# A change to a kernel

A Trainium2 kernel in raw Bass. Each change is traced through the code before it is run; then its result is given, and at the end why.

## The inputs

From the reference program:

~~~python
D_MODEL = 1024
BATCH = 1
SEQ = 512
DEPTH = 2
DEC_BATCH = 8
DEC_SEQ = 8
PAST_LEN = 256
PAGE_SIZE = 128
H_A = 4
DK_A = 64
DV_A = 2 * DK_A
H_B = 4
G_B = 2
R_B = H_B // G_B
DH_B = 128
CMP_LEN = 32
CMP_STRIDE = 16
SEL_BLOCK = 64
TOP_N = 16
WINDOW = 512
H_C = 4
DK_C = D_MODEL // 2 // H_C
DV_C = D_MODEL // H_C
GATE_RANK = 16
GATE_TAU = 16.0
GLA_CHUNK = 64
D_FF = 4 * D_MODEL
ROPE_THETA = 10000.0
Q_BLOCK = 128
EPS = 1e-6
N_EVEN = (DEPTH + 1) // 2
N_ODD = DEPTH // 2
EVEN_SIZES = [H_A * 2 * DK_A, H_A * 2 * DK_A, H_A * DV_A, H_B * DH_B] + [G_B * DH_B] * 6 + [H_B * 3]
EVEN_IN = sum(EVEN_SIZES)
EVEN_MIX = H_A * DV_A + H_B * DH_B
ODD_SIZES = [H_C * DK_C, H_C * DK_C, H_C * DV_C, H_C * DV_C, GATE_RANK]
ODD_IN = sum(ODD_SIZES)
kernel_name = "hybrid_diffattn_nsa_gla_adaln_step"
~~~

The reference program's inputs, by name, type and shape:

~~~text
x_prompt: float32 [1, 512, 1024]
x_sample: float32 [8, 8, 1024]
c_prompt: float32 [1, 1024]
c_sample: float32 [8, 1024]
cache_diff_k: float32 [1, 20, 128, 4, 2, 64]
cache_diff_v: float32 [1, 20, 128, 4, 128]
cache_cmp_kv: float32 [1, 20, 128, 2, 2, 128]
cache_sel_kv: float32 [1, 20, 128, 2, 2, 128]
state_win_kv: float32 [1, 8, 256, 2, 2, 128]
state_gla: float32 [1, 8, 4, 128, 256]
page_table: int32 [8, 2]
norm1_w: float32 [2, 1024]
norm2_w: float32 [2, 1024]
ada_w: float32 [2, 1024, 6144]
ada_b: float32 [2, 6144]
even_w_in: float32 [1, 1024, 3596]
even_w_out: float32 [1, 1024, 1024]
diff_lambda_w: float32 [1, 4, 64]
diff_subln_w: float32 [1, 128]
cmp_pe: float32 [1, 2, 32, 128]
cmp_w1: float32 [1, 2, 4096, 128]
cmp_w2: float32 [1, 2, 128, 128]
gla_w_in: float32 [1, 1024, 3088]
gla_w_gate: float32 [1, 16, 512]
gla_b_gate: float32 [1, 512]
gla_norm_w: float32 [1, 256]
gla_w_out: float32 [1, 1024, 1024]
mlp_w1: float32 [2, 1024, 4096]
mlp_w2: float32 [2, 4096, 1024]
final_norm_w: float32 [1024]
~~~

## The kernel

This version passes the check below. Parts that the changes do not touch are left out, as marked.

~~~python
from contextlib import ExitStack
import math
import numpy as np
import concourse.bass as bass
from concourse import mybir
P = 128
D = 1024
KC = D // P
SEQ = 512
NS, DS = 8, 8
TS = NS * DS
T = SEQ + TS
NT = SEQ // P
# ... lines 14 to 19 left out
HC, DKC, DVC = 4, 128, 256
RANK, TAU, GCH = 16, 16.0, 64
SUB = 16
NCH = SEQ // GCH
# ... lines 24 to 38 left out
def shape_constants():
    cols, at = {}, 0
    parts = []
    def put(name, a):
        nonlocal at
        a = np.asarray(a, np.float32).reshape(P, -1)
        cols[name] = (at, a.shape[1])
# ... lines 46 to 61 left out
    rows = np.arange(P) // (2 * DS)
    put("smask", np.where(np.arange(NS * NB_S)[None, :] // NB_S == rows[:, None], 0.0, NEG))
    j, i = np.arange(P)[:, None], np.arange(GCH)[None, :]
    put("tri", (j % GCH <= i).astype(np.float32))
    put("stri", ((j // DS == i // DS) & (j <= i) & (j < TS)).astype(np.float32))
    keep = np.ones(T)
    keep[0:SEQ:GCH] = 0
# ... lines 69 to 78 left out
    return np.ascontiguousarray(f32), np.ascontiguousarray(bf), cols
def decoder_program(nc, a, out, const_cols):
    ctx = ExitStack()
    with ctx, nc.allow_non_contiguous_dma(reason="small vectors, gate columns"):
        def sb(name, shape, dt=F32):
            return ctx.enter_context(nc.sbuf_tensor(name, shape, dt))
        def sem(name):
            return ctx.enter_context(nc.semaphore(name))
        ARENA = 21536
        ps = ctx.enter_context(nc.psum_tensor("ps", [P, 8, 512], F32))
# ... lines 89 to 92 left out
        with ExitStack() as first:
            wring, hbuf, xbuf, arena = [first.enter_context(nc.sbuf_tensor(name, shape, F32)) for name, shape in shapes]
# ... lines 95 to 123 left out
        QT = T // 4
# ... lines 125 to 156 left out
        rows = h_flat[:, NT * D:NT * D + 3 * P].rearrange("p (a b) -> p a b", a=3)
# ... lines 158 to 215 left out
        gv = cg(NT + 1, D)
# ... lines 217 to 221 left out
        go = arena[:, 0:2 * HC * T].rearrange("p (e h t) -> p e h t", e=2, h=HC)
# ... lines 223 to 225 left out
        gqd = cg(NCH, 3 * SUB)
        gqe = cg(2, T)
        gatt = cg(2, 5, GCH)
        gkdm = cg(NS, P)
        gebl = cg(2, NCH + NS)
        s0 = gscr[:, 0:4096].rearrange("p (r n e) -> p r n e", r=2, n=NS)
        fin = Carve(0)(NT + 1, D)
        sp_ = gscr[:, 4096:5120].rearrange("p (r e) -> p r e", r=4)
        gkdT = gscr[:, 5120:6400].rearrange("p (r t d) -> p r t d", r=2, t=NT + 1)
        kp_at = [6400 + NCH * SUB * i * (i + 1) // 2 for i in range(5)]
        gkp = [gscr[:, kp_at[i]:kp_at[i + 1]].rearrange("p (c j) -> p c j", c=NCH) for i in range(4)]
# ... lines 237 to 257 left out
        halves = [slice(0, HALF), slice(HALF, T)]
# ... lines 259 to 364 left out
        kv_loaded = [sem(f"kv_loaded{i}") for i in range(4)]
        gl_mm = sem("gl_mm")
        gl_kept = sem("gl_kept")
        gz_mm = sem("gz_mm")
        gz_abs = sem("gz_abs")
        gz_ln = sem("gz_ln")
        b_ready = sem("b_ready")
        gin_mm = sem("gin_mm")
        gin_kept = sem("gin_kept")
        r_mm = sem("r_mm")
        r_kept = sem("r_kept")
        r_exp = sem("r_exp")
        r_ready = sem("r_ready")
        eb_ready = sem("eb_ready")
        gsub_ready = sem("gsub_ready")
        ex_ready = sem("ex_ready")
        prep_ready = sem("prep_ready")
        kd_turned = sem("kd_turned")
        kd_kept = sem("kd_kept")
# ... lines 384 to 390 stand in the diff
        go_mm = sem("go_mm")
        os_mm = sem("os_mm")
        go_kept = sem("go_kept")
        gs_stored = sem("gs_stored")
        wg_loaded = sem("wg_loaded")
        fin_mm = sem("fin_mm")
        fin_kept = sem("fin_kept")
        s0_loaded = [sem(f"s0_loaded{i}") for i in range(2)]
        s0_stored = [sem(f"s0_stored{i}") for i in range(2)]
        fin_stored = sem("fin_stored")
        dve_chain = sem("dve_chain")
        act_chain = sem("act_chain")
        W_ADA0, W_IN, W_CMP, W_OUT = 0, 4, 18, 20
        W_MLP0 = W_OUT + 4
        W_GIN, W_GOUT = W_MLP0 + MLP_UNITS + 2, W_MLP0 + MLP_UNITS + 20
        W_R = tuple(W_GIN + n for n in (10, 11, 14, 15))
        W_MLP1 = W_GOUT + 4
        left_out = tuple(W_GIN + n for n in (-2, -1, 8, 9, 12, 13, 16, 17))
        assert W_MLP0 % WSLOTS == 0 and W_MLP1 % WSLOTS == 0
# ... lines 410 to 422 left out
        QA, KA, VA, QB, CKV, SKV, WKV = range(7)
# ... lines 424 to 460 left out
            place = kvb[v % KV_PLACES]
            return place[:, 2 * (s // 2) + pg, s % 2 * P:(s % 2 + 1) * P] if v % 2 else place[:, pg, s * P:(s + 1) * P]
        def cached_values(v, s, pg):
            if v % 2:
                return kvb[v % KV_PLACES][:, 2 * (s // 2) + pg, (2 + s % 2) * P:(3 + s % 2) * P]
            return kvb[v % KV_PLACES][:, 2 + pg, s * P:(s + 1) * P]
        def new_values(v, s):
            if v % 2:
                return (vw if s // 2 else vs)[0:TS, NT, s % 2 * P:(s % 2 + 1) * P]
            return va[0:TS, NT, s * P:(s + 1) * P]
        def page_columns(q):
            at = 16 * (8 * (q // 4) + 2 * (q % 4))
            return cxs[:, :, at:at + 32].rearrange("p r i -> p i r")
        def page_blocks(c):
            return ps[:, page_bank(c), :].rearrange("p (i r) -> p i r", r=CS)
        def page_bank(c):
            return (2, 3, 5, 1)[c % 4]
        V_STORES = 2 * (NT + 1) + NT + NS
# ... lines 479 to 484 stand in the diff
            return 2 * (gin_order.index((kind, n)) % 3)
        def gin_released(eng, kind, n):
            at = gin_order.index((kind, n))
            if at >= 3:
                was, m = gin_order[at - 3]
                if was == "u":
                    eng.wait_ge(gin_kept, m + 1)
                elif was == "z":
                    eng.wait_ge(gz_abs, m + 1)
                else:
                    eng.wait_ge(gl_kept, 1)
        def norm_steps(idx, k):
            return (KC + 1) * idx + 1 + k + 1
        def mlp_unit_used(layer, u):
            q, j = divmod(u, 8)
            return (up_mm if j < 4 else down_mm), 32 * layer + QUARTER * q + 2 * (j % 4 + 1)
        def used_up(n):
            if n < W_IN:
# ... lines 503 to 522 left out
        def _(sp):
# ... lines 524 to 529 left out
            small = [
                (rows[V1_N1:V1_N1 + 16, 0, :], a["norm1_w"].rearrange("l (k p) -> (l k) p", p=P)),
                (rows[V1_N2:V1_N2 + 16, 0, :], a["norm2_w"].rearrange("l (k p) -> (l k) p", p=P)),
                (rows[V1_ADAB:P, 0, :], a["ada_b"].rearrange("l (m p) -> (l m) p", p=P)),
                (rows[V2_FIN:V2_FIN + KC, 1, :], a["final_norm_w"].rearrange("(k p) -> k p", p=P)),
                (rows[V2_SUB:V2_SUB + 1, 1, :], a["diff_subln_w"]),
                (rows[V2_GLAN:V2_GLAN + 2, 1, :], a["gla_norm_w"].rearrange("o (k p) -> (o k) p", p=P)),
                (rows[V2_BG:V2_BG + HC, 1, :], a["gla_b_gate"].rearrange("o (k p) -> (o k) p", p=P)),
                (rows[V2_C:V2_C + KC, 1, :], a["c_prompt"].rearrange("b (k p) -> (b k) p", p=P)),
                (rows[V2_C + KC:V2_ROWS, 1, :], a["c_sample"].rearrange("b (k p) -> (b k) p", p=P)),
                (rows[0:2 * CL, 2, :], a["cmp_pe"].rearrange("o v l d -> (o v l) d")),
# ... lines 541 to 545 left out
            def load(n, src, k=KC, cols=None):
                if n >= WSLOTS:
                    sp.wait_ge(*used_up(n - WSLOTS))
                dst = slot(n, k) if cols is None else slot(n, k)[:, :, 0:cols]
                sp.dma_start(dst, src).then_inc(w_ready[n % WSLOTS], 16)
            def by_columns(w):
                v = w.rearrange("(k p) c -> p k c", p=P)
                return lambda n, cols=512: v[:, :, n * cols:(n + 1) * cols]
# ... lines 554 to 593 left out
            def load_mlp(base, layer):
                w1 = a["mlp_w1"][layer].rearrange("(k p) c -> p k c", p=P)
                w2 = a["mlp_w2"][layer].rearrange("(k p) c -> p k c", p=P)
                for u in range(MLP_UNITS):
                    q, j = divmod(u, 8)
                    cols = slice(j % 4 * 256, (j % 4 + 1) * 256)
                    src = w2[:, q * KC:(q + 1) * KC, cols] if j >= 4 else w1[:, :, q * D:(q + 1) * D][:, :, cols]
# ... lines 601 to 641 left out
        def _(pool):
# ... lines 643 to 666 left out
            kv = {CKV: (out[4].rearrange("e b t v g d -> (e b t) (v g d)"), out[10].rearrange("e n t v g d -> (e n t) (v g d)")),
# ... lines 668 to 670 left out
            for u, (j, t) in enumerate(pj_units):
# ... lines 672 to 681 left out
                elif j == CKV:
                    pool.dma_start(kv_out(*kv[j], t), tok[0:M, r % 3, :]).then_inc(tok_stored[r % 3], 16)
                elif j in (SKV, WKV):
# ... lines 685 to 690 left out
                    else:
                        o = kv_out(*kv[j], t)
# ... lines 693 to 726 left out
            for h in range(HC):
                pool.wait_ge(s_ready, NCH * (h + 1))
                pool.dma_start(out[7][0, 0, h], sp_[:, 0, :]).then_inc(gs_stored, 16)
                pool.wait_ge(st_kept, 8 * (h + 1))
# ... lines 731 to 741 left out
        def _(pe):
# ... lines 743 to 755 left out
            pe.transpose(ps[:, 0, 0:P], rows[:, 0, :], ident[:, :])
            pe.transpose(ps[:, 0, P:P + V2_ROWS], rows[0:V2_ROWS, 1, :], ident[0:V2_ROWS, 0:V2_ROWS])
            pe.transpose(ps[:, 0, 256:256 + 2 * CL], rows[0:2 * CL, 2, :], ident[0:2 * CL, 0:2 * CL]).then_inc(small_turned, 1)
            def ada_multiply(x, w):
                if x:
                    pe.wait_ge(ada_rows, x)
                for k in range(KC):
                    rows_k = slice(32 * (k % 4), 32 * (k % 4) + 9)
# ... lines 764 to 815 left out
            def norm_spreads(idx):
                pe.wait_ge(norm_rec, idx + 1)
                for q in range(4):
                    pick = ident[:, 32 * q:32 * q + 1].to_broadcast([P, P])
                    lo, hi = q * QT, min((q + 1) * QT, SEQ)
                    mm = pe.matmul(ps[:, 4, lo:hi], pick, rstd[:, 0:hi - lo], start=True, stop=True)
                    if q == 3:
                        mm = pe.matmul(ps[:, 5, 0:TS], pick, rstd[:, hi - lo:QT], start=True, stop=True)
# ... lines 824 to 935 left out
            def p_scores(v):
# ... lines 937 to 940 left out
                if h < HA:
                    lo = slice(64 * b, 64 * b + 64)
                    q, keys = qaT[lo, h, t * P:(t + 1) * P], kaT[lo, h, 0:W]
# ... lines 944 to 1074 left out
            def head_spreads(layer, h):
# ... lines 1076 to 1078 left out
                for q in range(4):
                    pick = ident[:, 32 * q + h:32 * q + h + 1].to_broadcast([P, P])
                    lo, hi = q * QT, min((q + 1) * QT, SEQ)
                    mm = pe.matmul(head_spread[:, lo:hi], pick, head_rate[:, 0:hi - lo], start=True, stop=True)
                    if q == 3:
                        mm = pe.matmul(head_spread[:, SEQ:T], pick, head_rate[:, hi - lo:QT], start=True, stop=True)
                mm.then_inc(hn_spread, 1)
            def out_projection(layer):
# ... lines 1087 to 1092 left out
                for m, k in order:
# ... lines 1094 to 1109 left out
                    hi, lo = w_hi[:, k, m % 2 * P:(m % 2 + 1) * P], w_lo[:, k, m % 2 * P:(m % 2 + 1) * P]
                    first, last = k == come[0], k == come[-1]
                    for i, cols in enumerate(halves):
                        bank = ps[:, 2 * (m % 4) + i, 0:HALF]
                        pe.matmul(bank, hi, h_hi[:, k, cols], start=first, stop=False)
                        pe.matmul(bank, hi, hT_r[:, k, cols], start=False, stop=False)
                    for i, cols in enumerate(halves):
                        mm = pe.matmul(ps[:, 2 * (m % 4) + i, 0:HALF], lo, h_hi[:, k, cols], start=False, stop=last)
# ... lines 1118 to 1120 left out
            def mlp(layer):
                with pe.Fori(0, 4) as q:
                    for j in range(8):
# ... lines 1124 to 1126 left out
                        for group in ([(0, 1)] if j == 0 else [(2 * j,), (2 * j + 1,)]):
# ... lines 1128 to 1134 left out
                            for k in range(KC):
# ... lines 1136 to 1139 left out
                                for g in group:
                                    c = g % 2
                                    banks = [ps[:, 2 * (g % 4) + i, 0:HALF] for i in range(2)]
                                    hi, lo = w_hi[:, k, c * P:(c + 1) * P], w_lo[:, k, c * P:(c + 1) * P]
                                    for bank, cols in zip(banks, halves):
                                        pe.matmul(bank, hi, x_hi[:, k, cols], start=k == 0, stop=False)
                                        pe.matmul(bank, hi, x_lo[:, k, cols], start=False, stop=False)
                                    for bank, cols in zip(banks, halves):
                                        mm = pe.matmul(bank, lo, x_hi[:, k, cols], start=False, stop=k == KC - 1)
# ... lines 1149 to 1157 left out
            def feature_tiles(tiles, split=None):
                for k in range(KC):
                    if split is not None:
                        pe.wait_ge(h_split, split + k + 2)
                    for pair, hi, lo, done in tiles:
                        for i, cols in enumerate(halves):
                            pe.matmul(ps[:, pair + i, 0:HALF], hi(k), xT_r[:, k, cols], start=k == 0, stop=False)
                            pe.matmul(ps[:, pair + i, 0:HALF], hi(k), hT_r[:, k, cols], start=False, stop=False)
                        for i, cols in enumerate(halves):
                            mm = pe.matmul(ps[:, pair + i, 0:HALF], lo(k), xT_r[:, k, cols], start=False, stop=k == KC - 1)
# ... lines 1168 to 1172 left out
            def weight_tile(u, c):
                _, w_hi, w_lo = unit(W_GIN + gin_unit[u])
                cols = slice(c % 2 * P, (c % 2 + 1) * P)
                return gin_pair("u", u), lambda k: w_hi[:, k, cols], lambda k: w_lo[:, k, cols], gin_mm
            pe.wait_ge(wg_loaded, 16)
            pe.wait_ge(ada_zero, 2)
            for at, (what, u) in enumerate(gin_order):
# ... lines 1180 to 1182 left out
                if what == "z":
                    pe.wait_ge(gl_kept, 1)
                    for i, cols in enumerate(halves):
                        mm = pe.matmul(ps[:, gin_pair("z", u) + i, 0:HALF], wg[0:RANK, u * P:(u + 1) * P], glT[0:RANK, cols], start=True, stop=True)
                    mm.then_inc(gz_mm, 1)
                    continue
                kind, c, t = gin[u]
                n = gin_unit[u]
                if u < QK:
                    pe.wait_ge(w_split, S_GIN + n + 1)
                elif t == 0:
                    pe.wait_ge(w_split, S_GIN + n + 2)
                if kind == "v":
                    token_tile([ps[:, gin_pair("u", u), :]], [(None, t)], W_GIN + n)
                elif u == 0:
                    feature_tiles([decay_tile(), weight_tile(u, c)], H_GIN + 1)
                else:
                    feature_tiles([weight_tile(u, c)])
                if u <= LATE[1]:
                    ada_late(1, u)
            def g_prepare(h):
                pe.wait_ge(prep_ready, h + 1)
                if h == 0:
                    pe.wait_ge(gin_kept, len(gin))
# ... lines 1207 to 1218 stand in the diff
                pe.matmul(ps[0:TS, 0, 4 * GCH:5 * GCH], gkp_s, gqe[:, h % 2, SEQ:T], start=True, stop=True).then_inc(att_mm, 1)
            def r_half(i):
                c, part = divmod(i, 2)
                if i % 4 == 0:
                    pe.wait_ge(w_split, S_GIN + 8 + c // 2 + 1)
                pe.wait_ge(r_kept, i) if i else pe.wait_ge(ada_kept, 2 * ADA)
                _, w_hi, w_lo = unit(W_R[c // 2])
                wide = slice(c % 2 * P, (c % 2 + 1) * P)
                for k in range(KC):
                    pe.matmul(ps[:, 7, 0:HALF], w_hi[:, k, wide], xT_r[:, k, halves[part]], start=k == 0, stop=False)
                    pe.matmul(ps[:, 7, 0:HALF], w_hi[:, k, wide], hT_r[:, k, halves[part]], start=False, stop=False)
                    mm = pe.matmul(ps[:, 7, 0:HALF], w_lo[:, k, wide], xT_r[:, k, halves[part]], start=False, stop=k == KC - 1)
                mm.then_inc(r_mm, 1)
            def g_states(h, p):
                x = 8 * h + p
                if x >= 2:
# ... lines 1235 to 1262 stand in the diff
                if h:
# ... lines 1264 to 1292 stand in the diff
                    for n in range(NS):
                        mm = pe.matmul(o[:, DS * n:DS * n + DS], s0[:, h % 2, n, e * P:(e + 1) * P],
# ... lines 1295 to 1301 stand in the diff
                g_prompt(h)
                if h + 1 < HC:
                    g_prepare(h + 1)
                    r_half(R_FIRST[h + 1] - 1)
                g_samples(h)
            pe.wait_ge(st_kept, 8 * HC)
            out_projection(1)
            norm_sums(3)
            norm_spreads(3)
            mlp(1)
            norm_sums(4)
            norm_spreads(4)
            for t in range(NT + 1):
                M = rows_of(t)
                for half in range(2):
                    c = 2 * t + half
                    if c >= 4:
                        pe.wait_ge(fin_kept, c - 3)
                    for w in range(4):
# ... lines 1321 to 1328 left out
        def _(act):
# ... lines 1330 to 1336 left out
            def h_round(idx, term, dst):
                for k in range(KC):
                    act.wait_ge(norm_x, norm_steps(idx, k) if k else (KC + 1) * idx + 1)
                    act.activation(dst[:, k, 0:SEQ], hT[:, k, 0:SEQ], ACT.Identity, bias=mod[:, term * KC + k, 0:1]).then_inc(h_high, 1)
                    if k == 0:
                        act.wait_ge(norm_x, (KC + 1) * idx + 2)
                        act.activation(dst[:, :, SEQ:T], hT[:, :, SEQ:T], ACT.Copy).then_inc(h_high, 1)
            def ada_keep(x):
# ... lines 1345 to 1347 left out
                act.activation(ada_row(x), ps[:, 6, 128:384], ACT.Copy).then_inc(ada_rows, 1)
            def keep_pages(v):
                if v == 1:
                    act.wait_ge(cmp_mm, 1)
                for q in range(0, 8, 2):
                    c = 8 * v + q
                    act.wait_ge(ctok_turned, c + 1)
                    act.activation(page_columns(q), page_blocks(c), ACT.Copy).then_inc(cxs_act, 1)
# ... lines 1356 to 1369 left out
            def round_unit(n, k=KC):
                raw, high, _ = unit(n, k)
                act.wait_ge(w_ready[n % WSLOTS], fills(n))
                act.activation(high, raw, ACT.Copy).then_inc(w_high, 1)
            def round_h(dst, chunks):
                for k in chunks:
                    act.activation(dst[:, k, :], hT[:, k, :], ACT.Copy).then_inc(h_high, 1)
            def modulate_first():
                for k in range(KC):
# ... lines 1379 to 1381 left out
                    if k == 1:
                        act.wait_ge(norm_x, KC + 1)
                        act.wait_ge(x_spilled, 16)
                        act.activation(xT_r[:, :, SEQ:T], hT[:, :, SEQ:T], ACT.Copy).then_inc(h_high, 1)
                    if k:
                        act.wait_ge(h_prompt, k)
                        act.activation(xT_r[:, k - 1, 0:SEQ], hT[:, k - 1, 0:SEQ], ACT.Copy).then_inc(h_high, 1)
                act.wait_ge(h_prompt, KC)
                act.activation(xT_r[:, KC - 1, 0:SEQ], hT[:, KC - 1, 0:SEQ], ACT.Copy).then_inc(h_high, 1)
# ... lines 1391 to 1397 left out
            act.activation(gwin_r[:, :, 0:12], gwin[:, :, :], ACT.Copy).then_inc(gate_exp, 1)
            for n in range(2, 4):
                round_unit(W_IN + n, 4)
            def keep_turn(u):
# ... lines 1402 to 1409 left out
                if (j, t) == (QA, NT):
                    act.wait_ge(scratch_zero, 2)
                    for m in range(2):
                        src = bank[64 * m:64 * m + 64, 0:4 * M].rearrange("p (h n s) -> p h n s", h=HA, n=NS)
                        for h in range(HA):
                            ins = act.activation(qAs[64 * m:64 * m + 64, :, h, DS * m:DS * m + DS], src[:, h], ACT.Copy, scale=DKA ** -0.5)
                elif (j, t) == (QB, NT):
                    for h in range(HB):
                        ins = act.activation(qBs[:, h // 2, :, DS * (h % 2):DS * (h % 2) + DS],
                                             bank[:, h * TS:(h + 1) * TS].rearrange("p (n s) -> p n s", n=NS), ACT.Copy, scale=DHB ** -0.5)
                elif j == QA:
                    ins = act.activation(qaT[:, :, t * P:(t + 1) * P], blocks, ACT.Copy, scale=DKA ** -0.5)
                elif j == QB:
                    ins = act.activation(qbT[:, :, t * P:(t + 1) * P], blocks, ACT.Copy, scale=DHB ** -0.5)
                elif j == KA:
                    ins = act.activation(kaT[:, :, t * P:t * P + M], blocks, ACT.Copy)
                elif j == CKV:
                    for v in range(2):
                        for g in range(GB):
                            at = g * (SEQ // CS) + t * (P // CS)
                            ins = act.activation(cxp[:, v, :, at:at + P // CS].rearrange("p r i -> p i r"),
                                                 blocks[:, 2 * v + g, :].rearrange("p (i r) -> p i r", r=CS), ACT.Copy)
                else:
                    dst = skT if j == SKV else wkT
                    ins = act.activation(dst[:, :, t * P:t * P + M], bank[:, 0:2 * M].rearrange("p (b m) -> p b m", b=2), ACT.Copy)
                ins.then_inc(turn_kept, 1)
            for u, (j, t) in enumerate(pj_units):
# ... lines 1437 to 1441 left out
                if has_act[u]:
# ... lines 1443 to 1446 left out
                    if j == VA:
                        ins = act.activation(va[0:M, t, :], bank, ACT.Copy)
                    elif j == CKV:
                        tok_slot_free(act, use_of[u])
                        ins = act.activation(tok[0:M, use_of[u] % 3, 256:512], bank[:, 256:512], ACT.Copy)
                    else:
                        ins = act.activation((vs if j == SKV else vw)[0:M, t, :], bank[:, 256:512], ACT.Copy)
# ... lines 1454 to 1467 left out
            def c_keep(h):
                act.wait_ge(cs_turned, h + 1)
                act.activation(ptc[0:NB_P, h, :], ps[0:NB_P, 7, :], ACT.Copy).then_inc(ptc_kept, 1)
# ... lines 1471 to 1480 left out
            def p_keep(w):
# ... lines 1482 to 1485 left out
                act.activation(ptb[:, w % 3, 0:(t + 1) * P], ps[:, 3 + w % 2, 0:(t + 1) * P], ACT.Copy).then_inc(pt_kept, 1)
# ... lines 1487 to 1501 left out
            act.activation(gb[:, :, :].rearrange("p (b c) t -> p b (c t)", b=2), ps[:, 3:5, 0:6 * TS], ACT.Copy).then_inc(gb_kept, 1)
# ... lines 1503 to 1505 left out
            act.activation(ptsc[0:NS * NB_S, :, :], ps[0:NS * NB_S, 6, 0:GB * P].rearrange("p (g c) -> p g c", g=GB), ACT.Copy).then_inc(ss_kept, 1)
            def s_keep_keys(v):
                for half in range(2):
# ... lines 1509 to 1512 left out
                    act.activation(kts[:, v % 2, 2 * half:2 * half + 2, :], ps[:, c % 3, :].rearrange("p (s t) -> p s t", s=2),
                                   ACT.Copy).then_inc(kt_kept, 1)
# ... lines 1515 to 1520 left out
            def s_keep_turn(v):
# ... lines 1522 to 1524 left out
                act.activation(ptb[:, v % 3, 0:PAST], ps[:, 5, 0:PAST], ACT.Copy)
                act.activation(ptb[0:TS, v % 3, PAST:PAST + P], ps[0:TS, 5, PAST:PAST + P], ACT.Copy).then_inc(spt_kept, 1)
# ... lines 1527 to 1540 left out
            def head_root(layer):
                act.wait_ge(hn_sum, layer + 1)
                act.activation(head_rate, ps[:, 7, 128:128 + QT], ACT.Sqrt, scale=1.0 / (DVC if layer else P), bias=eps[:, 0:1]).then_inc(hn_std, 1)
# ... lines 1544 to 1549 left out
            def w_round(layer, u):
# ... lines 1551 to 1554 left out
                act.activation(high, raw, ACT.Copy).then_inc(w_high, 1)
# ... lines 1556 to 1568 left out
            act.activation(gcols_hi, gcols[:, :, :], ACT.Copy).then_inc(h_high, 1)
# ... lines 1570 to 1577 left out
            def g_exps(h):
                b = gbt[:, h, :]
                bp = b[:, 0:SEQ].rearrange("p (c t) -> p c t", c=NCH)
# ... lines 1581 to 1600 left out
            for what, u in gin_order:
                if what == "z":
                    continue
                if what == "g":
                    act.wait_ge(gl_mm, 1)
                    act.activation(glT[0:RANK, :].rearrange("p (i c) -> p i c", i=2), ps[0:RANK, 0:2, 0:HALF], ACT.Copy).then_inc(gl_kept, 1)
# ... lines 1607 to 1612 left out
                act.wait_ge(gin_mm, u + 1)
                if u == V_HALF:
                    g_exps(0)
                M = rows_of(t)
                pair = gin_pair("u", u)
                if kind == "v":
                    ins = act.activation(gv[0:M, t, c * 512:(c + 1) * 512], ps[0:M, pair, :], ACT.Copy)
                else:
                    dst = {"q": gq, "k": gk}[kind][:, c, :]
                    ins = act.activation(dst.rearrange("p (i c) -> p i c", i=2), ps[:, pair:pair + 2, 0:HALF], ACT.Copy,
                                         scale=DKC ** -0.5 if kind == "q" else 1.0)
                ins.then_inc(gin_kept, 1)
                if u == QK:
                    decay_logs()
            def g_keep_turn(h):
                act.wait_ge(kd_turned, h + 1)
                if h >= 2:
                    act.wait_ge(st_mm, 8 * (h - 1))
                act.activation(gkdT[:, h % 2, 0:NT, :], ps[:, 1, :].rearrange("p (t d) -> p t d", t=NT), ACT.Copy).then_inc(kd_kept, 1)
# ... lines 1632 to 1638 stand in the diff
            def r_keep(i):
                act.wait_ge(r_mm, i + 1)
                act.activation(gr[:, i // 2, halves[i % 2]], ps[:, 7, 0:HALF], ACT.Copy).then_inc(r_kept, 1)
            def r_exps(i):
                act.wait_ge(r_kept, i + 1)
                if i >= 2:
                    act.wait_ge(r_ready, i - 1)
                act.activation(er[i % 2], gr[:, i // 2, halves[i % 2]], ACT.Exp, scale=-1.0).then_inc(r_exp, 1)
            def g_square(h):
                act.wait_ge(r_mm, 2 * KC)
                act.wait_ge(go_kept, h + 1)
                for e in range(2):
                    act.activation(xT[:, 2 * h + e, :], go[:, e, h, :], ACT.Square).then_inc(hn_sq, 1)
            g_keep_turn(0)
            for n in range(2):
                round_unit(W_R[n])
            for h in range(HC):
                if h + 1 < HC:
                    at, last = R_FIRST[h], R_FIRST[h + 1]
# ... lines 1658 to 1697 left out
            for c in range(2 * (NT + 1)):
# ... lines 1699 to 1701 left out
                act.activation(fin[0:M, t, half * 512:(half + 1) * 512], ps[0:M, c % 4, :], ACT.Copy).then_inc(fin_kept, 1)
        @block.vector
        def _(dve):
# ... lines 1705 to 1727 left out
            step(dve.tensor_scalar(cexp, cexp, 1.0, None, ALU.add))
# ... lines 1729 to 1733 left out
            dve.tensor_reduce(lam[:, 0:2], lprod[:, :, :], AX.X, ALU.add).then_inc(lam_ready, 1)
            dve.wait_ge(lam_ready, 2)
            step(dve.tensor_tensor(lam[:, 4:5], lam[:, 3:4], lam[:, 2:3], ALU.subtract))
            dve.tensor_scalar(lam[:, 5:6], lam[:, 4:5], -LAM_INIT, None, ALU.add).then_inc(lam_ready, 1)
# ... lines 1738 to 1741 left out
            def ada_add(x):
# ... lines 1743 to 1745 left out
                dve.tensor_tensor(mod[:, c:c + 2, :], ada_folded, bias.unsqueeze(2).to_broadcast([P, 2, 9]), ALU.add).then_inc(ada_kept, 1)
            def pe_columns(v):
                dve.tensor_copy(cxs[:, :, CROW - 2:CROW], peT[:, v * CL:(v + 1) * CL].rearrange("p (c r) -> p r c", r=CS)).then_inc(pe_col, 1)
            def cmp_sums(v):
                dve.wait_ge(cmp_mm, v + 1)
                step(dve.tensor_copy(lam[:, 6 + v:7 + v], ps[:, 4 * v, CROW - 2:CROW - 1]))
                dve.tensor_scalar(hids_by_block(v), cmp_sum(v), lam[:, 6 + v:7 + v], None, ALU.add).then_inc(cmp_exp, 1)
# ... lines 1753 to 1756 left out
            def cmp_silu(v):
                dve.wait_ge(act_chain, v + 1)
                step(dve.tensor_scalar(hids[:, v, :], hids[:, v, :], 1.0, None, ALU.add))
                step(dve.reciprocal(hids[:, v, :], hids[:, v, :]))
                dve.scalar_tensor_tensor(out=hids_by_block(v), in0=cmp_sum(v), scalar=lam[:, 6 + v:7 + v],
                                         in1=hids_by_block(v), op0=ALU.add, op1=ALU.mult).then_inc(cmp_hid, 1)
# ... lines 1763 to 1767 left out
            def mod_scale(term, w):
                step(dve.scalar_tensor_tensor(out=modA[:, :, :], in0=mod[:, (term + 1) * KC:(term + 2) * KC, :], scalar=1.0,
                                              in1=w.unsqueeze(2).to_broadcast([P, KC, 9]), op0=ALU.add, op1=ALU.mult))
# ... lines 1771 to 1778 left out
            def h_values(idx, term, dst, base):
# ... lines 1780 to 1785 left out
                def rest(k):
                    dve.wait_ge(norm_x, norm_steps(idx, k))
                    dve.wait_ge(h_high, base + k + (2 if k else 1))
                    dve.scalar_tensor_tensor(out=hT_r[:, k, 0:SEQ], in0=hT[:, k, 0:SEQ], scalar=mod[:, term * KC + k, 0:1],
                                             in1=dst[:, k, 0:SEQ].bitcast(F32), op0=ALU.add, op1=ALU.subtract).then_inc(h_split, 1)
                value(0)
                step(dve.tensor_tensor(hs_all, hs_all, spread_s, ALU.mult))
                dve.tensor_tensor(hs_seq, hs_seq, by_sequence(mod[:, term * KC:(term + 1) * KC, :]), ALU.add).then_inc(norm_x, 1)
# ... lines 1794 to 1820 left out
            dve.tensor_tensor(hs_seq, hs_seq, by_sequence(mod[:, 0:KC, :]), ALU.add).then_inc(norm_x, 1)
# ... lines 1822 to 1866 left out
            for u, (j, t) in enumerate(pj_units):
# ... lines 1868 to 1882 left out
                dve.tensor_tensor(o[:, :, 1, :], t1[:, :, 1, :], t2[:, :, 1, :], ALU.add).then_inc(tok_ready, 1)
                dve.wait_ge(tok_ready, r + 1)
            dve.wait_ge(gate_mm, 1)
            for rows_t, ts in ((slice(0, P), slice(0, NT)), (slice(0, TS), slice(NT, NT + 1))):
# ... lines 1887 to 1889 left out
                dve.tensor_tensor(gates[rows_t, ts, :], gates[rows_t, ts, :], part[:, :, 12:24], ALU.add).then_inc(gate_exp, 1)
# ... lines 1891 to 1893 left out
            def c_gates():
                dve.wait_ge(turn_kept, len(turns))
                dve.wait_ge(gate_exp, 8)
                dve.tensor_scalar(gates[:, 0:NT, :], gates[:, 0:NT, :], 1.0, None, ALU.add)
                step(dve.tensor_scalar(gates[0:TS, NT, :], gates[0:TS, NT, :], 1.0, None, ALU.add))
# ... lines 1899 to 1902 left out
            def c_sums():
                for v in range(2):
# ... lines 1905 to 1907 left out
                    dve.tensor_scalar(hidp[:, v, 0:2 * NB_P].rearrange("p (g i) -> p g i", g=GB), z, lam[:, 6 + v:7 + v], None, ALU.add).then_inc(cmpp_exp, 1)
            def c_silu():
                for v in range(2):
# ... lines 1911 to 1913 left out
                    step(dve.tensor_scalar(hv, hv, 1.0, None, ALU.add))
                    step(dve.reciprocal(hv, hv))
                    hg = hv.rearrange("p (g i) -> p g i", g=GB)
                    dve.scalar_tensor_tensor(out=hg, in0=z, scalar=lam[:, 6 + v:7 + v], in1=hg, op0=ALU.add, op1=ALU.mult).then_inc(cmpp_hid, 1)
# ... lines 1918 to 1921 left out
            def c_center():
                dve.wait_ge(cs_mm, 1)
                step(dve.tensor_tensor(s1[:, :, :].rearrange("p (h t) i -> p h (t i)", h=HB),
                                       ps[:, 7, 0:16 * NB_P].rearrange("p (h c) -> p h c", h=HB),
                                       const("cmask").unsqueeze(1).to_broadcast([P, HB, NT * NB_P]), ALU.add))
                step(dve.tensor_reduce(r16[:, 0, :], s1[:, :, :], AX.X, ALU.max))
                dve.tensor_tensor(s1[:, :, :], s1[:, :, :], r16[:, 0, :].unsqueeze(2).to_broadcast([P, 16, NB_P]), ALU.subtract).then_inc(cs_sub, 1)
            def c_weigh():
                dve.wait_ge(cs_exp, 1)
                step(dve.tensor_reduce(r16[:, 1, :], s1[:, :, :], AX.X, ALU.add))
# ... lines 1932 to 1979 left out
            step(dve.tensor_tensor(sc[:, :, :], ps[:, 7, 0:GB * P].rearrange("p (g c) -> p g c", g=GB)[:, :, 0:NS * NB_S],
                                   const("smask").unsqueeze(1).to_broadcast([P, GB, NS * NB_S]), ALU.add))
# ... lines 1982 to 1984 left out
            step(dve.tensor_reduce(r16[:, 1, 0:GB], sc[:, :, :], AX.X, ALU.add))
# ... lines 1986 to 2019 left out
            for h in range(HA):
                dve.scalar_tensor_tensor(out=hT[:, h, SEQ:T].rearrange("p (n s) -> p n s", n=NS), in0=osa[:, :, h, DS:2 * DS],
                                         scalar=lam[:, 5:6], in1=osa[:, :, h, 0:DS], op0=ALU.mult, op1=ALU.add)
# ... lines 2023 to 2029 left out
            for h in range(HB):
                g, r = h // 2, h % 2
                ins = dve.tensor_tensor(osb[:, :, g, DS * r:DS * r + DS], osb[:, :, g, DS * r:DS * r + DS],
                                        osb[:, :, 2 + g, DS * r:DS * r + DS], ALU.add)
            step(ins)
            for h in range(HB):
                g, r = h // 2, h % 2
                ins = dve.tensor_tensor(hT[:, HA + h, SEQ:T].rearrange("p (n s) -> p n s", n=NS),
                                        oc[:, g, :].rearrange("p (n r s) -> p n r s", n=NS, r=2)[:, :, r, :],
                                        osb[:, :, g, DS * r:DS * r + DS], ALU.add)
# ... lines 2040 to 2052 left out
            def residual(m, bank, term):
                g = mod[:, term * KC + m, :]
                cut = SEQ - HALF
                for src, cols in ((ps[:, bank, 0:HALF], slice(0, HALF)), (ps[:, bank + 1, 0:cut], slice(HALF, SEQ))):
                    dve.scalar_tensor_tensor(out=xT[:, m, cols], in0=src, scalar=g[:, 0:1], in1=xT[:, m, cols], op0=ALU.mult, op1=ALU.add)
# ... lines 2058 to 2060 left out
                return dve.tensor_tensor(xT[:, m, SEQ:T], xT[:, m, SEQ:T], xs_new[:, 0, :], ALU.add)
# ... lines 2062 to 2073 left out
            def mlp(layer):
                def quarter(q, ahead, then=False):
                    for j in range(8):
                        if j < ahead:
                            w_rest(layer, j + 2, q * 8)
                        for g in (2 * j, 2 * j + 1):
# ... lines 2080 to 2093 left out
                            else:
# ... lines 2095 to 2098 left out
                                for bank, cols in ((ps[:, pair, 0:HALF], slice(0, HALF)), (ps[:, pair + 1, 0:cut], slice(HALF, SEQ))):
                                    dve.scalar_tensor_tensor(out=xT[:, m, cols], in0=bank, scalar=gate[:, 0:1], in1=xT[:, m, cols],
                                                             op0=ALU.mult, op1=ALU.add)
# ... lines 2102 to 2105 left out
                                dve.tensor_tensor(xT[:, m, SEQ:T], xT[:, m, SEQ:T], xs_new[:, m % 2, :], ALU.add).then_inc(mlp_added, 1)
# ... lines 2107 to 2121 left out
            def decay_inputs(h):
# ... lines 2123 to 2126 left out
                dve.tensor_scalar(gtmp[:, h, :].rearrange("p (i c) -> p i c", i=2), src, bg, None, ALU.add)
                dve.tensor_scalar(gbt[:, h, :].rearrange("p (i c) -> p i c", i=2), src, bg, 0.0, ALU.add, ALU.min).then_inc(gz_abs, 1)
            def decay_sums():
# ... lines 2130 to 2132 left out
                for h in range(HC):
                    dve.tensor_tensor_scan(gbt[:, h, :], const("keep"), gtmp[:, h, :], 0.0, ALU.mult, ALU.add).then_inc(b_ready, 1)
                dve.wait_ge(b_ready, HC)
            def g_parts(h):
                b, q, k = gbt[:, h, :], gq[:, h, :], gk[:, h, :]
                bp = b[:, 0:SEQ].rearrange("p (c t) -> p c t", c=NCH)
                qp = q[:, 0:SEQ].rearrange("p (c t) -> p c t", c=NCH)
                kk = k[:, 0:SEQ].rearrange("p (c t) -> p c t", c=NCH)
                bs = b[:, SEQ:T].rearrange("p (n t) -> p n t", n=NS)
                return q, k, qp, kk, bp, bs
            def g_offsets(h):
# ... lines 2144 to 2149 left out
                for i in range(1, 4):
                    start = bp[:, :, i * SUB - 1:i * SUB]
                    n = (i + 1) * SUB
                    dve.tensor_tensor(gqd[:, :, (i - 1) * SUB:i * SUB], bp[:, :, i * SUB:n], start.to_broadcast([P, NCH, SUB]), ALU.subtract)
                    dve.tensor_tensor(gkp[i], start.to_broadcast([P, NCH, n]), bp[:, :, 0:n], ALU.subtract)
                dve.tensor_tensor(gkd[:, 0:SEQ].rearrange("p (c t) -> p c t", c=NCH), bp[:, :, GCH - 1:GCH].to_broadcast([P, NCH, GCH]), bp, ALU.subtract)
                dve.tensor_tensor(gkd[:, SEQ:T].rearrange("p (n t) -> p n t", n=NS), bs[:, :, DS - 1:DS].to_broadcast([P, NS, DS]), bs, ALU.subtract
                                  ).then_inc(gsub_ready, 1)
            def g_from_start(h):
                q, k, qp, kk, bp, bs = g_parts(h)
                dve.wait_ge(eb_ready, 2 * h + 2)
                if h >= 2:
                    dve.wait_ge(os_mm, h - 1)
                    dve.wait_ge(st_kept, 8 * (h - 1))
                dve.tensor_tensor(gqe[:, h % 2, :], q, geb, ALU.mult)
                dve.tensor_copy(gebl[:, h % 2, 0:NCH], geb[:, GCH - 1:SEQ:GCH])
                dve.tensor_copy(gebl[:, h % 2, NCH:NCH + NS], geb[:, SEQ + DS - 1:T:DS])
                dve.tensor_tensor(gkp[0], gkp[0], kk[:, :, 0:SUB], ALU.mult)
                dve.tensor_tensor(gkp_s, gkp_s, k[:, SEQ:T], ALU.mult)
            def g_from_blocks(h):
                q, k, qp, kk, bp, bs = g_parts(h)
                dve.wait_ge(ex_ready, h + 1)
                dve.tensor_tensor(gqd, gqd, qp[:, :, SUB:GCH], ALU.mult)
# ... lines 2173 to 2176 left out
            def g_scores(h):
# ... lines 2178 to 2180 left out
                step(dve.tensor_copy(gkdT[0:TS, h % 2, NT, :], ps[0:TS, 0, 384:512]))
                tri = const("tri")
                for i in range(4):
                    m = (i + 1) * SUB
                    cols = slice(i * SUB, m)
                    for lo in ((0, 64) if i < 3 else (0,)):
                        r = slice(lo, lo + m) if i < 3 else slice(0, P)
                        n = m if i < 3 else P
                        dve.tensor_tensor(gatt[r, h % 2, 0:4, cols], ps[r, 0, 0:4 * GCH].rearrange("p (t c) -> p t c", t=4)[:, :, cols],
                                          tri[r, cols].unsqueeze(1).to_broadcast([n, 4, SUB]), ALU.mult)
                dve.tensor_tensor(gatt[0:TS, h % 2, 4, :], ps[0:TS, 0, 4 * GCH:5 * GCH], const("stri")[0:TS, :], ALU.mult
                                  ).then_inc(att_kept, 1)
            def g_sample_keys(h):
                if h:
                    dve.wait_ge(st_mm, 8 * h)
                dve.tensor_tensor(gkdm[0:TS, :, :], gkdT[0:TS, h % 2, NT, :].unsqueeze(1).to_broadcast([TS, NS, P]),
                                  const("rowof")[0:TS, :].unsqueeze(2).to_broadcast([TS, NS, P]), ALU.mult).then_inc(gkdm_ready, 1)
            def g_chain(h):
                for p in range(4):
# ... lines 2200 to 2206 stand in the diff
                        if c + 1 == 4 and h:
                            dve.wait_ge(gs_stored, 16 * h)
                        if c == 0:
                            ins = dve.tensor_copy(sp_[:, 1, :], kv)
                        else:
                            ins = dve.scalar_tensor_tensor(out=sp_[:, (c + 1) % 4, :], in0=sp_[:, c % 4, :], scalar=gebl[:, h % 2, c:c + 1],
                                                           in1=kv, op0=ALU.mult, op1=ALU.add)
                        ins.then_inc(s_ready, 1)
                        dve.wait_ge(s_ready, NCH * h + c + 1)
                    dve.sem_inc(st_kept, 1)
                    if h == 0 and p < 2:
                        rest_unit(W_R[p], S_GIN + 8 + p)
                    if h + 1 < HC:
                        if p == 1:
                            g_offsets(h + 1)
                        elif p == 2:
                            g_from_start(h + 1)
                        elif p == 3:
                            g_from_blocks(h + 1)
            def g_sample_states(h):
                dve.wait_ge(os_mm, h + 1)
# ... lines 2228 to 2236 stand in the diff
                dve.wait_ge(r_exp, i + 1)
                step(dve.tensor_scalar(er[i % 2], er[i % 2], 1.0, None, ALU.add))
                step(dve.reciprocal(er[i % 2], er[i % 2]))
                dve.scalar_tensor_tensor(out=gr[:, c, cols], in0=gr[:, c, cols], scalar=v2T[:, V2_GLAN + c % 2:V2_GLAN + c % 2 + 1],
                                         in1=er[i % 2], op0=ALU.mult, op1=ALU.mult).then_inc(r_ready, 1)
            def g_gated(h):
                dve.wait_ge(r_mm, 2 * KC)
                dve.wait_ge(go_kept, h + 1)
                for e in range(2):
                    ins = dve.tensor_tensor(hT[:, 2 * h + e, :], go[:, e, h, :], gr[:, 2 * h + e, :], ALU.mult)
                return ins
            for u in range(len(gin)):
                if u < 12 and u % 2 == 0:
                    rest_unit(W_GIN + u // 2 + 2, S_GIN + u // 2 + 2, KC if u < 4 else 4)
                if u >= 2:
                    ada_add(LATE_AT[1] + u - 2)
                if 1 <= u <= HC:
                    decay_inputs(u - 1)
# ... lines 2255 to 2264 left out
            step(dve.memset(gatt[:, :, :, :], 0.0))
# ... lines 2266 to 2317 left out
_OUTS = [(1, SEQ, D), (NS, DS, D), (1, 1, SEQ, HA, 2, DKA), (1, 1, SEQ, HA, 2 * DKA), (1, 1, SEQ, 2, GB, DHB),
         (1, 1, SEQ, 2, GB, DHB), (1, 1, SEQ, 2, GB, DHB), (1, 1, HC, DKC, DVC), (1, NS, DS, HA, 2, DKA),
         (1, NS, DS, HA, 2 * DKA), (1, NS, DS, 2, GB, DHB), (1, NS, DS, 2, GB, DHB), (1, NS, PAST, 2, GB, DHB),
         (1, NS, HC, DKC, DVC)]
# ... lines 2322 to 2336 left out
~~~

## The check

Each version is built for the chip and then run in the instruction-level simulator with its race detector on. The run must end, and the outputs must be finite and agree with the reference within bounds. A version can fail by a data race, a semaphore race, a deadlock, NaN or inf, wrong values, a read of memory that it has not written, or a refusal by the build. The simulator fills memory that was never written with NaN and refuses most reads of bytes that still belong to an earlier tile. The race detector takes semaphore waits and drains, with what follows from them, as order. Queue order serves between TensorE's matmuls and transposes, except in the row-tile case below; on another engine it does not order a compute instruction's write after an earlier compute instruction's read, whatever the distance. It also counts as data races, when nothing orders them, two engines on one PSUM bank and 32-partition quadrant, reads included; two matmuls from different row tiles of one tiling mode into one bank and quadrant; and two Pool instructions in which different Q7 cores both read or both write the same 16 partitions, the cores being counted from each operand's start partition. A wait on an engine's compute instruction covers its earlier compute instructions. Most reads of SBUF or PSUM bytes last written under another tensor's name are refused, padding included.

## Change 1, to the kernel above

~~~diff
--- before.py
+++ after.py
@@ -384,7 +384,6 @@
         att_mm = sem("att_mm")
         att_kept = sem("att_kept")
         st_mm = sem("st_mm")
-        st_first = sem("st_first")
         gkdm_ready = sem("gkdm_ready")
         st_kept = sem("st_kept")
         s_ready = sem("s_ready")
@@ -479,6 +478,10 @@
         gin_unit = [u // 2 if u < QK else 4 + 2 * ((u - QK) // (NT + 1)) for u in range(len(gin))]
         gin_used = [2 * n + 2 if n < 4 else QK + (NT + 1) * ((n - 4) // 2 + 1) for n in range(8)]
         R_FIRST = (0, 6, 11, 16)
+        def state_banks(p):
+            return (5, 6) if p % 2 == 0 else (1, 2) if p < 4 else (3, 4)
+        def state_sequence(p, w):
+            return p - 4 + 4 * w
         gin_order = ([("g", 0), ("u", 0), ("u", 1), ("z", 0), ("u", 2), ("z", 1), ("u", 3), ("z", 2), ("u", 4), ("z", 3)]
                      + [("u", u) for u in range(5, len(gin))])
         def gin_pair(kind, n):
@@ -1207,12 +1210,12 @@
                 if h:
                     pe.wait_ge(att_kept, h)
                     pe.wait_ge(kd_kept, h)
+                    pe.wait_ge(st_kept, 8 * h - 4)
                 for t in range(NT):
                     pe.transpose(ps[:, 1, t * P:(t + 1) * P], gkd[:, t * P:(t + 1) * P], ident[:, :])
                 pe.transpose(ps[0:TS, 0, 384:512], gkd[:, SEQ:T], ident[:, :]).then_inc(kd_turned, 1)
-                for c in range(NCH):
-                    lo = 64 * (c % 2)
-                    for i in range(4):
+                for c, i in [(2 * k + w, i) for k in range(NCH // 2) for i in range(4) for w in range(2)]:
+                        lo = 64 * (c % 2)
                         rhs = gqd[:, c, (i - 1) * SUB:i * SUB] if i else gqe[:, h % 2, c * GCH:c * GCH + SUB]
                         pe.matmul(ps[lo:lo + (i + 1) * SUB, 0, c // 2 * GCH + i * SUB:c // 2 * GCH + (i + 1) * SUB],
                                   gkp[i][:, c, :], rhs, start=True, stop=True)
@@ -1235,28 +1238,30 @@
                     pe.wait_ge(st_kept, x - 1)
                 for w in range(2):
                     if p < 4:
+                        rows = slice(64 * w, 64 * w + 64)
+                        lhs, rhs = gkdT[rows, h % 2, p, :], gv[rows, p, h * DVC:(h + 1) * DVC]
+                    else:
+                        rows = slice(32 * w, 32 * w + 32)
+                        lhs, rhs = gkdm[rows, state_sequence(p, w), :], gv[rows, NT, h * DVC:(h + 1) * DVC]
+                    mm = pe.matmul(ps[:, state_banks(p)[w], 0:DVC], lhs, rhs, start=True, stop=True)
+                mm.then_inc(st_mm, 1)
+            def g_outs(h, k):
+                pe.wait_ge(s_ready, NCH * h + 2 * k + 1)
+                for e in range(2):
+                    cols = slice(e * 4 * GCH + k * GCH, e * 4 * GCH + (k + 1) * GCH)
+                    for w in range(2):
                         lo = slice(64 * w, 64 * w + 64)
-                        lhs, rhs = gkdT[lo, h % 2, p, :], gv[lo, p, h * DVC:(h + 1) * DVC]
-                    else:
-                        lhs, rhs = gkdm[0:TS, 2 * (p - 4) + w, :], gv[0:TS, NT, h * DVC:(h + 1) * DVC]
-                    if p < 4 and w:
-                        pe.wait_ge(st_first, 4 * h + p + 1)
-                    mm = pe.matmul(ps[:, 5 + x % 2, w * DVC:(w + 1) * DVC], lhs, rhs, start=True, stop=True)
-                    if p < 4 and w == 0:
-                        mm.then_inc(st_first, 1)
-                mm.then_inc(st_mm, 1)
-            def g_out(h, c):
-                if c:
-                    pe.wait_ge(s_ready, NCH * h + c)
-                    pe.wait_ge(go_mm, NCH * h + c)
-                lo = slice(64 * (c % 2), 64 * (c % 2) + 64)
-                for e in range(2):
-                    o = ps[:, 3 + e, c * GCH:(c + 1) * GCH]
-                    if c:
-                        pe.matmul(o, sp_[:, c % 4, e * P:(e + 1) * P], gqe[:, h % 2, c * GCH:(c + 1) * GCH], start=True, stop=False)
-                    mm = pe.matmul(o, gv[lo, c // 2, h * DVC + e * P:h * DVC + (e + 1) * P], gatt[lo, h % 2, c // 2, :],
-                                   start=c == 0, stop=True)
-                mm.then_inc(go_mm, 1)
+                        mm = pe.matmul(ps[:, 3 + w, cols], gv[lo, k, h * DVC + e * P:h * DVC + (e + 1) * P], gatt[lo, h % 2, k, :],
+                                       start=True, stop=k == 0 and w == 0)
+                        if e and k == 0 and w == 0:
+                            mm.then_inc(go_mm, 1)
+                    for w in range(2):
+                        c = 2 * k + w
+                        if c:
+                            mm = pe.matmul(ps[:, 3 + w, cols], sp_[:, c % 4, e * P:(e + 1) * P], gqe[:, h % 2, c * GCH:(c + 1) * GCH],
+                                           start=False, stop=True)
+                            if e:
+                                mm.then_inc(go_mm, 1)
             def g_prompt(h):
                 pe.wait_ge(att_kept, h + 1)
                 pe.wait_ge(kd_kept, h + 1)
@@ -1264,29 +1269,26 @@
                     pe.wait_ge(go_kept, h)
                 g_states(h, 0)
                 g_states(h, 1)
-                g_out(h, 0)
+                g_outs(h, 0)
                 last = R_FIRST[min(h + 1, HC - 1)]
                 if 0 < h < HC - 1:
                     for i in range(R_FIRST[h], last - 3):
                         r_half(i)
                 g_states(h, 2)
-                g_out(h, 1)
-                g_out(h, 2)
+                g_outs(h, 1)
                 g_states(h, 3)
-                g_out(h, 3)
                 if h == 0:
                     for i in range(last - 3):
                         r_half(i)
                 if h + 1 < HC:
                     r_half(last - 3)
-                g_out(h, 4)
-                g_out(h, 5)
+                g_outs(h, 2)
                 if h + 1 < HC:
                     r_half(last - 2)
-                g_out(h, 6)
-                g_out(h, 7)
+                g_outs(h, 3)
             def g_samples(h):
                 pe.wait_ge(s0_loaded[h % 2], 16 * (h // 2 + 1))
+                pe.wait_ge(st_kept, 8 * h + 4)
                 for e in range(2):
                     o = ps[:, 2, e * TS:(e + 1) * TS]
                     pe.matmul(o, gv[0:TS, NT, h * DVC + e * P:h * DVC + (e + 1) * P], gatt[0:TS, h % 2, 4, :], start=True, stop=True)
@@ -1295,7 +1297,9 @@
                                        gqe[:, h % 2, SEQ + DS * n:SEQ + DS * n + DS], start=False, stop=True, skip_group_check=True)
                 mm.then_inc(os_mm, 1)
                 pe.wait_ge(gkdm_ready, h + 1)
-                for p in range(4, 8):
+                g_states(h, 4)
+                pe.wait_ge(go_kept, h + 1)
+                for p in range(5, 8):
                     g_states(h, p)
             g_prepare(0)
             for h in range(HC):
@@ -1632,7 +1636,8 @@
             def g_keep_prompt(h):
                 act.wait_ge(go_mm, NCH * (h + 1))
                 for e in range(2):
-                    act.activation(go[:, e, h, 0:SEQ], ps[:, 3 + e, :], ACT.Copy)
+                    act.activation(go[:, e, h, 0:SEQ].rearrange("p (k w t) -> p w k t", k=NCH // 2, w=2),
+                                   ps[:, 3:5, e * 4 * GCH:(e + 1) * 4 * GCH].rearrange("p w (k t) -> p w k t", k=NCH // 2), ACT.Copy)
             def g_keep_samples(h):
                 act.wait_ge(os_mm, h + 1)
                 act.activation(go[:, :, h, SEQ:T], ps[:, 2, 0:2 * TS].rearrange("p (e t) -> p e t", e=2), ACT.Copy).then_inc(go_kept, 1)
@@ -2200,7 +2205,7 @@
                     dve.wait_ge(st_mm, 8 * h + p + 1)
                     for w in range(2):
                         c = 2 * p + w
-                        kv = ps[:, 5 + (8 * h + p) % 2, w * DVC:(w + 1) * DVC]
+                        kv = ps[:, state_banks(p)[w], 0:DVC]
                         if NCH * h + c + 1 >= 4:
                             last = NCH * h + c + 1 - 4
                             dve.wait_ge(go_mm, last + 1)
@@ -2228,9 +2233,9 @@
                 for p in range(4, 8):
                     dve.wait_ge(st_mm, 8 * h + p + 1)
                     for w in range(2):
-                        n = 2 * (p - 4) + w
+                        n = state_sequence(p, w)
                         ins = dve.scalar_tensor_tensor(out=s0[:, h % 2, n, :], in0=s0[:, h % 2, n, :], scalar=gebl[:, h % 2, NCH + n:NCH + n + 1],
-                                                       in1=ps[:, 5 + (8 * h + p) % 2, w * DVC:(w + 1) * DVC], op0=ALU.mult, op1=ALU.add)
+                                                       in1=ps[:, state_banks(p)[w], 0:DVC], op0=ALU.mult, op1=ALU.add)
                     ins.then_inc(st_kept, 1)
             def r_gate(i):
                 c, cols = i // 2, halves[i % 2]
~~~

### Trace

1. Hunks in order.
- Semaphore `st_first` is removed.
- `state_banks(p)` is added: even p gives banks (5,6), p=1,3 give (1,2), p=5,7 give (3,4). `state_sequence(p, w)` = p-4+4w is added.
- `g_prepare`: adds `pe.wait_ge(st_kept, 8 * h - 4)` for h>0 and reorders the score matmuls in bank 0.
- `g_states`: each w gets its own bank at columns 0:256. Sample states use 32-row slices.
- `g_out` becomes `g_outs(h, k)`: banks 3+w, columns e*256+k*64. The `go_mm` self-waits go.
- `g_prompt`: calls `g_outs` for k=0..3.
- `g_samples`: waits on `st_kept` 8h+4 and, before p=5, on `go_kept` h+1.
- ACT `g_keep_prompt` gets a new view. DVE `g_chain` and `g_sample_states` read the new banks.

2. Score order. The list gives k=0: i=0 w=0, i=0 w=1, i=1 w=0, and so on to k=3, i=3, w=1, that is c=7. All 32 pairs (c,i) remain. Each matmul has K=128, `start=True, stop=True`, and accumulates nothing, so clearing the bank's bits costs nothing. Outputs start at partition 0 or 64. The body's indentation matches the single `for`. No value depends on the order.

3. Row tiles in `g_states`. For p<4, w=0 reads rows 0:64 and w=1 rows 64:128. At p=0 they write banks 5 and 6, at p=1 banks 1 and 2. For p>=4 the rows are 0:32 and 32:64, again in two banks. Can two row tiles meet in one bank? Not inside one call. The removed `st_first` wait guarded only the old shared bank, and each w now has its own. One 256-column fp32 output is 1 KiB, within a bank.

4. Sample operands. Sequence n owns tokens 8n..8n+7. For w=0, p=4..7 gives n=0..3, tokens 0..31; for w=1, n=4..7, tokens 32..63. The 32-row slices therefore hold every nonzero row of `gkdm` for that n. DVE uses the same `state_sequence` for `s0` and `gebl`, so all eight states are updated once. `gkdm` rows 0:TS are written before `gkdm_ready`, which PE awaits.

5. Reuse of state banks. The retained wait is `pe.wait_ge(st_kept, x - 1)`, meaning that state x-2 has been consumed.
- h=0: p=2 (x=2) waits for 1, covering p=0 in banks 5,6. p=3 waits for 2, covering p=1. p=4 waits for 3, covering p=2. p=6 covers p=4, and p=7 (wait 6) covers p=5 in 3,4.
- Head h+1: p=0 waits for 8h+7, covering p=6. p=1 waits for 8h+8, covering p=7.

The increment sits on the w=1 matmul. MATMULs complete in program order by the Trainium skill's TensorE page, so it covers w=0 as well.

6. Bank 1 against the transposes. `g_prepare(h+1)` writes bank 1 after `g_prompt(h)`. Its wait is `st_kept` 8(h+1)-4 = 8h+4, so DVE has read p=3 from banks 1,2. For h=0 no states precede, and `gin_kept, len(gin)` releases the input projection. The next state in bank 1, p=1, follows `pe.wait_ge(kd_kept, h + 1)`, after ACT's read.

7. Bank 2 against sample outputs. State p=3 w=1 used rows 64:128, while the sample value matmul uses rows 0:64 in the same bank. Queue order would not serve across these row tiles. `pe.wait_ge(st_kept, 8 * h + 4)` goes through the completed DVE read and orders them. In the other direction, the next head's p=1 write follows `pe.wait_ge(go_kept, h)` in `g_prompt`, which follows ACT's sample copy from bank 2.

8. `g_outs` arithmetic. k=0: value matmuls for chunks 0 and 1 start in banks 3 and 4. Chunk 0 has no state matmul within the head. Chunk 1 adds `sp_[:, 1]`. k=1 uses chunks 2,3 with states 2,3; k=3 uses chunks 6,7 with states 2,3 again. Could `start=True` clear a live partial sum? In one e, bank 3's start is followed by bank 4's start, then each bank's accumulate. The next start in either bank comes after its group closes. The Trainium skill's PSUM page limits the clearing to one bank and its written quadrants, so both groups survive.

9. Row tiles in banks 3,4. In `g_outs`, bank 3 sees 64-row tile 0 and full-height state matmuls; bank 4 sees tile 64 and full-height ones. No two row tiles of one mode share a bank there, so the dropped `go_mm` self-waits are no longer needed for that.

10. `s_ready` and `go_mm`. The state for chunk c comes from DVE step c-1. `g_outs(h, k)` needs chunk 2k+1, hence 8h+2k+1, exactly its wait. PE issues `g_states(h,k)` first each time. On DVE, step c waits for `go_mm` 8h+c-2.
- k=0 needs step 0, `go_mm` 8h-2, available from the previous head.
- k=1 needs step 2: `go_mm` 8h, available.
- k=2 needs step 4: 8h+2, given by k=0.
- k=3 needs step 6: 8h+4, given by k=1.
- Step 7 needs 8h+5, given by k=2.

Increments are two per k, always at e=1: chunk 0 on its value matmul, the others on the state matmul. The head total is eight, as `g_keep_prompt` expects. `sp_` slot (c+1)%4 was last read by chunk c-3, which that DVE wait covers, except at c=3 for h>0, where the last reader is Pool's store of the previous head's `sp_[:, 0, :]` and DVE's wait on `gs_stored` covers it, so overwriting is safe.

11. Banks 3,4 against sample states. `pe.wait_ge(go_kept, h + 1)` precedes p=5. Does it cover the prompt copy? The increment is on the sample copy; the ACT call order between 1658 and 1697 is left out, and the name and previous use (releasing banks 3,4 to the next prompt) fit prompt first. The next `g_outs(h+1, 0)` follows p=1's wait for `st_kept` 8h+8, so DVE has finished p=7 in banks 3,4.

12. Could that new wait form a cycle? `go_kept` needs all `go_mm` and `os_mm`, both issued earlier on PE. The r halves up to `R_FIRST[h+1]-1` and `g_prepare(h+1)` also precede it. DVE blocks in `g_sample_states` on p=5. A cycle would arise if ACT, before its sample copy, awaited something DVE produces later, such as `r_ready`; the placement is left out. No printed line makes the cycle.

The new `st_kept` 8h+4 waits are met by `g_chain(h)`, whose `sem_inc` for p=3 precedes `g_offsets`-type work and whose inputs are already issued.

13. ACT view. The destination splits columns as (k w t) with 4,2,64, so column 128k+64w+t is chunk 2k+w. The source is bank 3+w, column e*256+64k+t. Shapes [128,2,4,64] match with three free dimensions. ScalarE may read PSUM, and every source column was written. DVE reads `ps[:, bank, 0:DVC]`, one PSUM input each, with matching 256-element outputs.

14. The head sequence ends with `st_kept` 8*HC before `out_projection(1)`. `go_kept` 4 was awaited within samples(3), so banks 1 to 6 are released there.

15. Weighing: the riskiest new access is bank 2 passing from row tile 64 to row tile 0, closed by `pe.wait_ge(st_kept, 8 * h + 4)`. The next is banks 3,4 lent to the sample states, closed by `go_kept` and p=1's `st_kept` wait. The residual risk is the unseen ACT order around the new `go_kept` wait. The forecast is a pass.

Verdict before the run: it passes the check (chance of passing: 86 in 100).

### Result

The version passed the check. It also gave the right result on a Trainium2 chip.

## Why change 1 passed

A near version failed with a data race:

~~~text
PsumBankConflict: PSUM bank conflict (core 0): PE WRITE(ps) and the earlier DVE READ(ps) both use PSUM bank 2, partitions 0-31, and nothing orders them: the earlier instruction is DVE instruction #1256 and engine PE is only synchronized with DVE instructions through #1255.
[cut]
~~~

From that version to this one:

~~~diff
--- before.py
+++ after.py
@@ -1289,4 +1289,5 @@
             def g_samples(h):
                 pe.wait_ge(s0_loaded[h % 2], 16 * (h // 2 + 1))
+                pe.wait_ge(st_kept, 8 * h + 4)
                 for e in range(2):
                     o = ps[:, 2, e * TS:(e + 1) * TS]
~~~

The tightest place is PSUM bank 2. `state_banks(3)` is `(1, 2)`, so DVE's last prompt step, c=7, reads bank 2. `g_samples` then writes its outputs to `ps[:, 2, ...]`.

On PE, `g_outs(h, 3)` waits for `s_ready` 8h+7. That covers step c=6, which reads bank 1, but not step 7. The added `pe.wait_ge(st_kept, 8 * h + 4)` waits for the `sem_inc` that DVE makes after its own wait on step 7's `s_ready`. The DVE read has therefore finished.

In heads 0 to 2, `g_prepare(h + 1)` runs before `g_samples(h)` and already waits for `st_kept` 8h+4. The last head has no `g_prepare` after it, so there the new line (`st_kept` 28) is the only cover.

The near version lacks only that line. Its message reports a PE write against a DVE read in bank 2, with PE synchronized one DVE instruction short (#1255 against #1256). The likely pair is step 7 of the last head and the first sample matmul; the message does not name the head. The deciding rule comes from the message and the stated check: two engines on one bank and quadrant need an order. The PSUM page of the Trainium skill also calls such an overlap a collision.

The trace in hindsight. Step 7 decided it: it named bank 2 passing from the p=3 state to the sample outputs, and closed it with `st_kept` 8h+4 through the DVE read. It did not note that only the last head depends on the new line.

Step 12 is false where it says the `sem_inc` for p=3 "precedes `g_offsets`-type work". `g_offsets(h + 1)` runs at p=1 and `g_from_start(h + 1)` at p=2, both before that increment; only `g_from_blocks(h + 1)` follows it. No cycle results: the `os_mm` that `g_from_start(h + 1)` awaits belongs to the previous head's samples.

Steps 11 and 12 rested on left-out ACT call order. The pass shows no deadlock and no detected race around the new `go_kept` wait.

To carry over. When PSUM banks are reassigned so that two phases share one, check that the writer waits for the last read of that bank by another engine, and check the final loop trip separately, where a wait in the next trip's preparation is missing.
